# A change to a kernel

A Trainium2 kernel in Tile for eight cores. Each change is traced through the code before it is run; then its result is given, and at the end why.

## The inputs

From the reference program:

~~~python
D_MODEL = 2048
BATCH = 1
SEQ = 512
DEPTH = 1
EPS = 1e-6
HEAD_DIM = 128
GLA_HEADS = 4
GLA_DK = 64
GLA_DV = 128
GLA_GATE_RANK = 16
GLA_TAU = 16.0
GLA_CHUNK = 64
DIL_HEADS = 12
DIL_PATTERNS = ((128, 1), (512, 4), (2048, 16))
ROPE_THETA = 500000.0
ROPE_DIM = HEAD_DIM // 4
MASK_VALUE = -1e30
PEER_HEADS = 8
PEER_NKEYS = 128
PEER_NEXPERTS = PEER_NKEYS * PEER_NKEYS
PEER_QDIM = 256
PEER_TOPK = 16
PEER_TOKEN_BLOCK = 128
GLA_QK_W = GLA_HEADS * GLA_DK
GLA_V_W = GLA_HEADS * GLA_DV
DIL_W = DIL_HEADS * HEAD_DIM
MIX_W = GLA_V_W + DIL_W
IN_SPLITS = (GLA_QK_W, GLA_QK_W, GLA_V_W, GLA_GATE_RANK, GLA_GATE_RANK, GLA_V_W, DIL_W, DIL_W, DIL_W)
IN_W = sum(IN_SPLITS)
kernel_name = 'hybrid_gla_dilated_peer_encoder'
_drawn_inputs = setup_float32
def setup_float32(seed: int = 0) -> dict:
    key = jax.random.key(0)
    ks = jax.random.split(key, 16)
    f32 = jnp.float32
    def nrm(k, shape, scale):
        return jax.random.normal(k, shape, f32) * scale
    def gain(k, shape):
        return 1.0 + 0.02 * jax.random.normal(k, shape, f32)
    L = DEPTH
    return {
        'x': nrm(ks[0], (BATCH, SEQ, D_MODEL), 1.0),
        'norm1_g': gain(ks[1], (L, D_MODEL)),
        'w_in': nrm(ks[2], (L, D_MODEL, IN_W), D_MODEL ** -0.5),
        'gla_up_f': nrm(ks[3], (L, GLA_GATE_RANK, GLA_QK_W), GLA_GATE_RANK ** -0.5),
        'gla_bias_f': nrm(ks[4], (L, GLA_QK_W), 0.1),
        'gla_up_b': nrm(ks[5], (L, GLA_GATE_RANK, GLA_QK_W), GLA_GATE_RANK ** -0.5),
        'gla_bias_b': nrm(ks[6], (L, GLA_QK_W), 0.1),
        'gla_out_g': gain(ks[7], (L, GLA_V_W)),
        'q_norm_g': gain(ks[8], (L, HEAD_DIM)),
        'k_norm_g': gain(ks[9], (L, HEAD_DIM)),
        'w_out': nrm(ks[10], (L, MIX_W, D_MODEL), MIX_W ** -0.5),
        'norm2_g': gain(ks[11], (L, D_MODEL)),
        'peer_w_query': nrm(ks[12], (L, D_MODEL, PEER_HEADS * PEER_QDIM), D_MODEL ** -0.5),
        'peer_sub_keys': nrm(ks[13], (L, PEER_HEADS, 2, PEER_NKEYS, PEER_QDIM // 2), (PEER_QDIM // 2) ** -0.5),
        'peer_down': nrm(ks[14], (L, PEER_NEXPERTS, D_MODEL), D_MODEL ** -0.5),
        'peer_up': nrm(ks[15], (L, PEER_NEXPERTS, D_MODEL), PEER_HEADS ** -0.5),
    }
def setup_float32(seed=0):
    import zlib
    import numpy as np
    out = dict(_drawn_inputs(seed))
    spreads = {}
    factors = {'gla_bias_f': 3.024,
     'gla_bias_b': 2.943,
     'gla_out_g': 12.24,
     'q_norm_g': 6.661,
     'k_norm_g': 5.796,
     'norm2_g': 10.897}
    for name, (base, spread) in spreads.items():
        noise = np.random.default_rng([zlib.crc32(name.encode()), seed]).standard_normal(out[name].shape)
        drawn = base * np.exp(spread * noise) if base else spread * noise
        out[name] = jnp.asarray(drawn.astype(out[name].dtype))
    for name, factor in factors.items():
        out[name] = (out[name] * factor).astype(out[name].dtype)
    return out
def setup_inputs():
    return {k: jnp.asarray(v).astype(jnp.bfloat16) for k, v in setup_float32(0).items()}
~~~

## The kernel

This version passes the check below. Parts that the changes do not touch are left out, as marked.

~~~python
import numpy as np
from concourse import mybir
import concourse.bass as bass
BF, F16, F32 = mybir.dt.bfloat16, mybir.dt.float16, mybir.dt.float32
U16, I32 = mybir.dt.uint16, mybir.dt.int32
AL = mybir.AluOpType
AF = mybir.ActivationFunctionType
AX = mybir.AxisListType
EPS = 1e-6
DBG = []
def input_shard_spec():
    e = ("core_a", "core_b", "hbm")
    return {
        "norm2_g": (None, e),
        "w_out": (None, None, e),
        "peer_w_query": (None, None, e),
        "peer_sub_keys": (None, e, None, None, None),
    }
def _consts():
    a = np.arange(128)
    ident = np.eye(128)
    d = a[:, None] - (np.arange(896)[None, :] - 384)
    c = (abs(d) <= 64) * 1.0 + ((d % 4 == 0) & (abs(d) <= 256)) + (d % 16 == 0)
    T = np.where(c > 0, np.log(np.maximum(c, 1e-9)), -1e30)
# ... lines 25 to 31 left out
    ang = np.arange(512, dtype=np.float32)[:, None] * inv[None, :].astype(np.float32)
    cs = np.concatenate([np.cos(ang), np.sin(ang)], 1).reshape(4, 128, 32).transpose(1, 0, 2).reshape(128, 128)
    iota = np.broadcast_to(np.arange(128)[None], (128, 128))
    band = np.zeros((128, 240))
# ... lines 36 to 38 left out
    dg = np.tile(np.eye(16), (8, 1))
# ... lines 40 to 43 left out
    for S_ in range(8):
        for a_ in range(16):
            perm[a_:128:32, S_, 16 * S_ + a_] = 1
    return perm.reshape(128, 1024).astype(np.float16), c16, np.ascontiguousarray(cs).astype(np.float32), T.astype(np.float32), gla, masks
def kernel(tc, ins, outs):
    nc = tc.nc
    V, S, G, PE = nc.vector, nc.scalar, nc.gpsimd, nc.tensor
    x = ins["x"][0]
    w_in = ins["w_in"][0]
    out = outs[0][0]
    pid = nc.partition_id()
    groups = [list(range(8))]
    cp, c16, ccs, cT, cg, cm = _consts()
    def allx(dst, src, pat, kind):
        with tc.collective(replica_groups=groups, shared_outs=[dst], sems=1) as cc:
            (r,) = cc.sems
            inc = cc.remote_dma_broadcast_einops(dst, src, remote_sem=r, **{kind: pat})
            cc.wait_inc(r, inc, acquire=[dst])
    AG = "R p f -> S p R f"
    AA = "R p S f -> S p R f"
    P = tc.sbuf_pool(name="P", bufs=1)
    PS = tc.psum_pool(name="ps", bufs=8)
    with P as p, PS as ps:
        def bank(shape=(128, 512), dt=F32, name="bk"):
            return ps.tile(list(shape), dt, name=name, tag="b")
        cons = p.tile([128, 512], F16, name="cons")
        id16, iota16, band16, dg16 = cons[:, 0:128], cons[:, 128:256], cons[:, 256:496], cons[:, 496:512]
        ident = p.tile([128, 128], F32, name="ident")
        cs = p.tile([128, 128], F32, name="cs")
        idb = p.tile([128, 128], BF, name="idb")
        mhalf = p.tile([128, 32], F32, name="mhalf")
        V.memset(mhalf[:], -0.5)
        rows = p.tile([16, 128], BF, name="rows")
        rows2 = p.tile([8, 128], BF, name="rows2")
        gcols = p.tile([128, 32], F32, name="gcols")
        rs1 = p.tile([128, 4], F32, name="rs1")
        mixT = p.tile([128, 2, 512], F16, name="mixT")
        wo = p.tile([128, 16, 256], BF, name="wo", tag="wo")
        wq = p.tile([128, 16, 256], BF, name="wq", tag="wq")
        xc = p.tile([128, 4, 256], BF, name="xc", tag="xc")
        keys = p.tile([128, 2, 128], BF, name="keys")
        keysT = p.tile([128, 2, 128], F16, name="keysT")
        wt = [p.tile([128, 16, 512], BF, name=f"dT{i}", tag="wt", bufs=4) for i in range(2)]
        rt = [p.tile([128, 4, 2048], BF, name=f"rt{i}", tag="wt", bufs=4) for i in range(2)]
        V_MULT = AL.mult
        with tc.sbuf_pool(name="E", bufs=1) as e:
            xhT = e.tile([128, 16, 512], BF, name="xhT")
            wA = e.tile([128, 16, 512], BF, name="wA")
            wB = e.tile([128, 16, 288], BF, name="wB")
            X = tc.sbuf_pool(name="X", bufs=1)
            xp = X.__enter__()
            xt = [xp.tile([128, 2048], BF, name=f"xt{i}") for i in range(4)]
# ... lines 96 to 100 left out
            def wload(dst, c0, n):
                nc.sync.dma_start(out=dst, in_=w_in[:, bass.ds(c0, n)].rearrange("(k p) c -> p k c", p=128))
            isd = ((pid >> 1) | (pid >> 2)) & 1
            T = e.tile([128, 896], F32, name="T")
            gc = e.tile([128, 516], F32, name="gc")
            mk = e.tile([128, 2, 128], I32, name="mk")
            ub = e.tile([128, 2, 2, 64], BF, name="ub")
            gq = e.tile([128, 2, 32], BF, name="gq")
            V.memset(ub[:], 0.0)
            for kq in range(4):
                for c0, off, n in ((0, pid * 128 + isd * (pid * 128 + 1056), 128), (128, pid * 128 + 256 + isd * (pid * 128 + 2336), 128), (256, pid * 0 + 1024, 32)):
                    nc.sync.dma_start(out=wB[:, 4 * kq:4 * kq + 4, c0:c0 + n], in_=w_in[512 * kq:512 * kq + 512, bass.ds(off, n)].rearrange("(k p) c -> p k c", p=128))
            for kq in range(4):
                for c0, off in ((0, pid * 256 + 512 + isd * 672), (128, pid * 256 + 640 + isd * 2080)):
                    nc.sync.dma_start(out=wA[:, 4 * kq:4 * kq + 4, c0:c0 + 128], in_=w_in[512 * kq:512 * kq + 512, bass.ds(off, 128)].rearrange("(k p) c -> p k c", p=128))
            nc.sync.dma_start(out=gq[:, 0, :], in_=ins["q_norm_g"][0:1, 0:32].to_broadcast([128, 32]))
            nc.sync.dma_start(out=gq[:, 1, :], in_=ins["k_norm_g"][0:1, 0:32].to_broadcast([128, 32]))
            nc.sync.dma_start(out=cs[:], in_=nc.inline_tensor(ccs, name="c_cs")[:, :])
            wload(wA[:, :, 256:512], pid * 256 + 1056 + isd * 3072, 256)
            for i, n in enumerate(("f", "b")):
                nc.sync.dma_start(out=ub[16 * i:16 * i + 16, :, i, :], in_=ins["gla_up_" + n][0][:, bass.ds((pid & 1) * 128, 128)].rearrange("r (h c) -> r h c", h=2))
                nc.sync.dma_start(out=ub[32:33, :, i, :], in_=ins["gla_bias_" + n][0:1, bass.ds((pid & 1) * 128, 128)].rearrange("r (h c) -> r h c", h=2))
            nc.sync.dma_start(out=rows2[0:2, :], in_=ins["norm2_g"][0].rearrange("(k p) -> k p", p=128))
            nc.sync.dma_start(out=rows2[2:3, :], in_=ins["q_norm_g"][0:1, :])
            nc.sync.dma_start(out=rows2[3:4, :], in_=ins["k_norm_g"][0:1, :])
            nc.sync.dma_start(out=rows2[4:6, :], in_=ins["gla_out_g"][0:1, bass.ds((pid & 1) * 256, 256)].rearrange("o (k p) -> (o k) p", p=128))
            nc.sync.dma_start(out=gc[:], in_=nc.inline_tensor(cg, name="c_g")[:, :])
            nc.sync.dma_start(out=mk[:], in_=nc.inline_tensor(cm, name="c_m")[:, :].rearrange("p (a b) -> p a b", a=2))
            nc.sync.dma_start(out=T[:], in_=nc.inline_tensor(cT, name="c_T")[:, :])
            dn, up = ins["peer_down"][0], ins["peer_up"][0]
            for i in range(2):
                nc.sync.dma_start_transpose(wt[i][:, :, :], dn[bass.ds(pid * 2048 + i * 512, 512), :])
            nc.sync.dma_start(out=wo[:], in_=ins["w_out"][0].rearrange("(k p) c -> p k c", p=128))
            nc.sync.dma_start(out=xc[:], in_=x[:, bass.ds(pid * 256, 256)].rearrange("(n p) c -> p n c", p=128))
            nc.sync.dma_start(out=keys[:], in_=ins["peer_sub_keys"][0, 0].rearrange("c k d -> k c d"))
            def rload(i):
                for q in range(4):
                    nc.sync.dma_start(out=rt[i][:, q, :], in_=dn[bass.ds(pid * 2048 + 1024 + i * 512 + q * 128, 128), :])
            rload(0)
            V.tensor_copy(out=ident[:], in_=id16)
            V.tensor_copy(out=idb[:], in_=id16)
            ss = e.tile([128, 8], F32, name="ss")
            m1 = e.tile([128, 4], F32, name="m1")
            rs = e.tile([128, 16], F32, name="rs")
            xn = [xp.tile([128, 2048], F16, name=f"xn{i}") for i in range(3)]
            gb = bank([128, 32], BF, name="gb")
            PE.transpose(gb[:, 0:16], rows[0:16, :], idb[0:16, 0:16])
            V.tensor_copy(out=gcols[:, 0:16], in_=gb[:, 0:16])
            for tt in range(4):
                for hf in range(2):
                    tb = bank([128, 8, 128], BF, name="tb")
                    for k in range(8):
                        PE.transpose(tb[:, k, :], xt[tt][:, (8 * hf + k) * 128:(8 * hf + k + 1) * 128], idb[:])
                    (S.copy if hf else V.tensor_copy)(out=xhT[:, 8 * hf:8 * hf + 8, tt * 128:(tt + 1) * 128], in_=tb[:])
            w16B, w16A = wB[:].bitcast(F16), wA[:].bitcast(F16)
            for k in range(16):
                (G if k % 4 == 3 else V).tensor_scalar(out=w16B[:, k, :], in0=wB[:, k, :], scalar1=gcols[:, k:k + 1], scalar2=None, op0=AL.mult)
            for tt in range(4):
                if tt % 2 == 0:
                    S.activation(out=xn[tt // 2][:], in_=xt[tt][:], func=AF.Square, accum_out=ss[:, tt:tt + 1])
                else:
                    V.tensor_tensor_reduce(out=xn[2][:], in0=xt[tt][:], in1=xt[tt][:], scale=1.0, scalar=0.0,
                                           op0=AL.mult, op1=AL.add, accum_out=ss[:, tt:tt + 1])
            V.tensor_scalar(out=m1[:], in0=ss[:, 0:4], scalar1=1.0 / 2048, scalar2=EPS, op0=AL.mult, op1=AL.add)
            G.tensor_tensor(out=rs1[:], in0=m1[:], in1=mhalf[:, 0:4], op=AL.pow)
            V.tensor_scalar(out=rs[:, 4:8], in0=m1[:], scalar1=EPS, scalar2=None, op0=AL.mult)
            V.tensor_copy(out=rs[:, 0:4], in_=rs1[:])
            V.tensor_scalar(out=rs[:, 8:12], in0=rs1[:], scalar1=0.125, scalar2=None, op0=AL.mult)
            V.tensor_scalar(out=rs[:, 12:16], in0=rs1[:], scalar1=0.5, scalar2=None, op0=AL.mult)
            for k in range(16):
                V.tensor_scalar(out=w16A[:, k, 0:256], in0=wA[:, k, 0:256], scalar1=gcols[:, k:k + 1], scalar2=None, op0=AL.mult)
            def gain(ks):
                for k in ks:
                    if k % 2:
                        V.tensor_scalar(out=w16A[:, k, 256:512], in0=wA[:, k, 256:512], scalar1=gcols[:, k:k + 1], scalar2=None, op0=AL.mult)
                    else:
                        S.activation(out=w16A[:, k, 256:512], in_=wA[:, k, 256:512], func=AF.Copy, scale=gcols[:, k:k + 1])
            X.__exit__(None, None, None)
            def proj(w, n0, n1):
                acc = [bank(name="acc") for _ in range(4)]
                def step(k):
                    for tt in range(4):
                        PE.matmul(acc[tt][:, 0:n1 - n0], lhsT=xhT[:, k, tt * 128:(tt + 1) * 128], rhs=w[:, k, n0:n1], start=(k == 0), stop=(k == 15))
                def row(tt):
                    for k in range(16):
                        PE.matmul(acc[tt][:, 0:n1 - n0], lhsT=xhT[:, k, tt * 128:(tt + 1) * 128], rhs=w[:, k, n0:n1], start=(k == 0), stop=(k == 15))
                return acc, step, row
            with tc.If(pid < 2) as cmp:
                with tc.manual_schedule():
                    gla(tc, nc, bank, proj, xhT, w16A, w16B, rs, gain, id16, ident, gc, mk, ub, gcols, rows2, idb, mixT, mhalf)
            with cmp.Else():
                with tc.manual_schedule():
                    dil(tc, nc, bank, proj, xhT, w16A, w16B, rs, gain, id16, cs, T, gq, gcols, rows2, idb, mixT, mhalf)
        with tc.sbuf_pool(name="L", bufs=1) as l:
            mx = l.tile([128, 8, 1024], F16, name="mx", tag="mx")
            for i in range(2):
                V.tensor_copy(out=mx[:, i, 0:4], in_=wt[i][:, 15, 508:512])
            allx(mx[:], mixT[:].rearrange("p h t -> p (h t)"), AG, "repeat")
            V.tensor_copy(out=rt[1][:, :, 0:1], in_=mx[:, 0:4, 0:1])
            V.tensor_copy(out=wq[:, 0:4, 0:1], in_=mx[:, 0:4, 0:1])
            rload(1)
            nc.sync.dma_start(out=wq[:], in_=ins["peer_w_query"][0].rearrange("(k p) c -> p k c", p=128))
            wu = wo[:, 0:2, :].rearrange("p a b -> p (a b)")
            def warm(n):
                sb = bank(name="wm")
                for _ in range(n):
                    PE.matmul(sb[:], lhsT=idb[:], rhs=wu, start=True, stop=True)
            def flip(i):
                t = l.tile([128, 16, 512], BF, name=f"dT{2 + i}", tag="gAB"[0:2] + "AB"[i])
                wt.append(t)
                for q in range(4):
                    for hf in range(2):
                        fbk = bank([128, 8, 128], BF, name="fl")
                        for k in range(8):
                            PE.transpose(fbk[:, k, :], rt[i][:, q, (8 * hf + k) * 128:(8 * hf + k + 1) * 128], idb[:])
                        (S.copy if hf else V.tensor_copy)(out=t[:, 8 * hf:8 * hf + 8, q * 128:(q + 1) * 128], in_=fbk[:])
            flip(0)
            x1 = l.tile([128, 4, 256], F32, name="x1")
            s1 = l.tile([128, 4], F32, name="s1")
            V.tensor_scalar(out=s1[:], in0=rs1[:], scalar1=1.0, scalar2=None, op0=AL.min)
            z = l.tile([128, 4, 256], F16, name="z", tag="z")
            zj = l.tile([128, 4, 256], F16, name="zj", tag="z2")
            ymine = l.tile([128, 1032], F16, name="ymine", tag="ym")
            sq = l.tile([128, 4], F32, name="sq")
            yT = bank([128, 2, 512], F16, name="yT")
            kt = bank([128, 2, 128], BF, name="kt")
            for c in range(2):
                PE.transpose(kt[:, c, :], keys[:, c, :], idb[:])
            V.tensor_copy(out=keysT[:], in_=kt[:])
            for tt in range(4):
# ... lines 231 to 236 left out
                if tt > 0:
                    for m in range(2):
                        PE.transpose(yT[:, m, (tt - 1) * 128:tt * 128], z[:, tt - 1, m * 128:(m + 1) * 128], id16)
            for m in range(2):
                PE.transpose(yT[:, m, 384:512], z[:, 3, m * 128:(m + 1) * 128], id16)
            V.tensor_scalar(out=ymine[:, 1024:1028], in0=sq[:], scalar1=1.0 / 256, scalar2=None, op0=AL.mult)
            V.scalar_tensor_tensor(out=ymine[:, 1028:1032], in0=sq[:], scalar=1.0 / 256, in1=ymine[:, 1024:1028], op0=AL.mult, op1=AL.subtract)
            V.tensor_scalar(out=ymine[:, 0:512], in0=yT[:, 0, :], scalar1=gcols[:, 16:17], scalar2=None, op0=AL.mult)
            S.activation(out=ymine[:, 512:1024], in_=yT[:, 1, :], func=AF.Copy, scale=gcols[:, 17:18])
            ya = l.tile([128, 8, 1032], F16, name="ya", tag="ya")
            allx(ya[:], ymine[:], AG, "repeat")
# ... lines 248 to 250 left out
            def upload(i):
                u = p.tile([128, 4, 2048], BF, name=f"up{i}", tag="wt", bufs=4)
                upt[i] = u
                V.tensor_copy(out=u[:, :, 0:1], in_=(ijg[:, 0, 0:4].unsqueeze(2) if i < 2 else ya[:, 0:4, 0:1]))
                for q in range(4):
                    e0 = i * 512 + q * 128
                    nc.sync.dma_start(out=u[:, q, :], in_=up[bass.ds(pid * 2048 + e0, 128), :])
            upload(2)
            upload(3)
            rho = l.tile([128, 4], F32, name="rho")
            sqa = l.tile([128, 8, 4], F32, name="sqa")
            s2 = l.tile([128, 4], F32, name="s2")
# ... lines 263 to 266 left out
            V.scalar_tensor_tensor(out=rho[:], in0=rho[:], scalar=1.0 / 8, in1=s2[:], op0=AL.mult, op1=AL.add)
            G.tensor_tensor(out=rho[:], in0=rho[:], in1=mhalf[:, 0:4], op=AL.pow)
            qT = l.tile([128, 2, 512], F16, name="qT", tag="ym")
            sc = l.tile([128, 4, 2, 128], F32, name="sc", tag="sc")
            rhob = l.tile([128, 512], F32, name="rhob", tag="z2")
# ... lines 272 to 289 left out
            act = [l.tile([128, 384], F16, name=f"act{i}") for i in range(16)]
            def down(n):
                i = (n + 8) % 16
                db = bank(name="db")
                for k in range(16):
                    PE.matmul(db[:, 0:384], lhsT=wt[i // 4][:, k, (i % 4) * 128:(i % 4) * 128 + 128], rhs=ya[:, k // 2, (k % 2) * 512:(k % 2) * 512 + 384], start=(k == 0), stop=(k == 15))
                S.activation(out=act[i][:], in_=db[:, 0:384], func=AF.Gelu_apprx_tanh)
            ms = tc.manual_schedule()
            ms.__enter__()
            v16 = l.tile([128, 4, 2, 16], F32, name="v16")
            i16 = l.tile([128, 4, 2, 16], U16, name="i16")
            cand = l.tile([128, 4, 256], F32, name="cand", tag="cand")
            bs = l.tile([128, 4, 16], F32, name="bs")
            bp = l.tile([128, 4, 16], U16, name="bp")
            gd = l.tile([128, 4, 16], F32, name="gd")
            gs = l.tile([128, 4], F32, name="gs")
            ij = l.tile([128, 2, 4, 16], U16, name="ij")
            ijf = l.tile([128, 2, 4, 16], F16, name="ijf")
            i16f = l.tile([128, 4, 2, 16], F16, name="i16f")
            sel = l.tile([128, 4, 16], F32, name="sel")
            pay = l.tile([128, 4, 96], F16, name="pay")
            pm = l.tile([128, 8, 48], F16, name="pm")
            pm3 = l.tile([128, 8, 16], F16, name="pm3")
# ... lines 313 to 315 left out
            cmx = l.tile([128, 16, 32], F16, name="cmx")
            G.memset(cmx[:], 0.0)
            perm = p.tile([128, 8, 128], F16, name="perm", tag="xc")
            nc.sync.dma_start(out=perm[:], in_=nc.inline_tensor(cp, name="c_p")[:, :].rearrange("p (a b) -> p a b", a=8))
            def top16(vals, idx, src):
                V.max(out=vals[:, 0:8], in_=src)
                V.max_index(out=idx[:, 0:8], in_max=vals[:, 0:8], in_values=src)
                V.match_replace(out=src, in_to_replace=vals[:, 0:8], in_values=src, imm_value=-1e30)
                V.max(out=vals[:, 8:16], in_=src)
                V.max_index(out=idx[:, 8:16], in_max=vals[:, 8:16], in_values=src)
            def topk(tt):
                for m in range(2):
                    top16(v16[:, tt, m, :], i16[:, tt, m, :], sc[:, tt, m, :])
                V.tensor_tensor(out=cand[:, tt, :].rearrange("p (a b) -> p a b", b=16),
                                in0=v16[:, tt, 0, :].unsqueeze(2).to_broadcast([128, 16, 16]),
                                in1=v16[:, tt, 1, :].unsqueeze(1).to_broadcast([128, 16, 16]), op=AL.add)
                top16(bs[:, tt, :], bp[:, tt, :], cand[:, tt, :])
            def decode(t0, t1):
# ... lines 334 to 342 left out
                for m in range(2):
                    oh = l.tile([128, 64, 16], F16, name="oh", tag="z", bufs=1)
# ... lines 345 to 355 left out
            iota8 = l.tile([128, 128, 8], F16, name="iota8", tag="z2")
# ... lines 357 to 359 left out
            yrep = l.tile([128, 8, 2, 8, 16], F16, name="yrep", tag="gr")
            for m in range(2):
                G.tensor_copy(out=yrep[:, :, m], in_=ya[:, :, bass.ds(pid * 16 + (m * 512 + 384), 16)].unsqueeze(2).to_broadcast([128, 8, 8, 16]))
            for i in range(3):
                down(i)
            pT = bank([128, 128], F16, name="pT3")
            PE.transpose(pT[0:96, :], pay[:, 3, :], id16)
            V.tensor_copy(out=pm3[0:96], in_=pT[0:96, :].rearrange("p (s a) -> p s a", a=16))
            pr3 = l.tile([128, 8, 16], F16, name="pr3")
            allx(pr3[:], pm3[:], AA, "rearrange")
            gpy = l.tile([128, 8192], F16, name="gpy", tag="mx")
            ybig = gpy[:, 6144:8192]
            for c in range(4):
                yp = bank([128, 4, 128], name="yp")
                for k in range(4):
                    kk = 4 * c + k
                    PE.matmul(yp[:, k, :], lhsT=yrep[:, kk // 2, kk % 2].rearrange("p r a -> p (r a)"), rhs=id16, start=True, stop=True)
                S.copy(out=ybig[:, c * 512:(c + 1) * 512], in_=yp[:].rearrange("p a b -> p (a b)"))
            down(3)
            topk(0)
            px = bank([128, 96], name="px")
            PE.matmul(px[:], lhsT=pr3[0:96].rearrange("p r a -> p (r a)"), rhs=id16[0:96, 0:96], start=True, stop=True)
            gat = l.tile([128, 96], F32, name="gat")
            idx = l.tile([128, 16], I32, name="idx")
            V.tensor_copy(out=gat[:], in_=px[:])
            V.scalar_tensor_tensor(out=idx[:], in0=gat[:, 0:16], scalar=128.0, in1=gat[:, 32:48], op0=AL.mult, op1=AL.add)
            pre = l.tile([128, 16], F32, name="pre")
            gel = l.tile([128, 16], F32, name="gel")
            gD, ugs = {}, {}
            def fetch(g):
                gt4 = l.tile([128, 4, 2048], BF, name="gt4", tag="gA" + "AB"[g % 2])
                for a in range(4 * g, 4 * g + 4):
                    gD[a] = gt4[:, a % 4, :]
                    G.indirect_dma_start(gD[a], None, dn, bass.IndirectOffsetOnAxis(ap=idx[:, a:a + 1], axis=0))
            def dots(g, lo=0, hi=4):
                for a in range(4 * g + lo, 4 * g + hi):
                    pv = gD[a].bitcast(F16)
                    V.tensor_tensor(out=pv, in0=gD[a], in1=ybig, op=AL.mult)
                    S.activation(out=pv, in_=pv, func=AF.Copy, accum_out=pre[:, a:a + 1])
            def gate(g):
                gs4 = slice(4 * g, 4 * g + 4)
                S.activation(out=gel[:, gs4], in_=pre[:, gs4], func=AF.Gelu_apprx_tanh)
                V.tensor_tensor(out=gel[:, gs4], in0=gel[:, gs4], in1=gat[:, 64 + 4 * g:68 + 4 * g], op=AL.mult)
                V.tensor_tensor(out=cmx[:, gs4, 0:16], in0=dg16.unsqueeze(1).to_broadcast([128, 4, 16]), in1=gel[:, gs4].unsqueeze(2).to_broadcast([128, 4, 16]), op=AL.mult)
            def rows_up(g):
                ut = [p.tile([128, 2, 2048], BF, name="ug" + t, tag=t) for t in ("wo", "wq")]
                ugs[g] = [ut[n // 2][:, n % 2, :] for n in range(4)]
                if g > 0:
                    rows_up2(g, 0, 4)
            def rows_up2(g, lo, hi):
                for n in range(lo, hi):
                    G.indirect_dma_start(ugs[g][n], None, up, bass.IndirectOffsetOnAxis(ap=idx[:, 4 * g + n:4 * g + n + 1], axis=0))
            fetch(0)
# ... lines 413 to 419 left out
            for tt in range(3):
                PE.transpose(pT[0:96, tt * 128:(tt + 1) * 128], pay[:, tt, :], id16)
            V.tensor_copy(out=pm[0:96].rearrange("p s (t a) -> p t s a", a=16), in_=pT[0:96, :].rearrange("p (t s a) -> p t s a", s=8, a=16))
            pr = l.tile([128, 8, 48], F16, name="pr")
            allx(pr[:], pm[:], AA, "rearrange")
            rows_up(0)
            rows_up2(0, 0, 2)
            dots(0, 0, 2)
            down(11)
            xb = [bank([128, 48], F32, name="xb") for _ in range(3)]
            for q in range(3):
                for r in range(8):
                    PE.matmul(xb[q][:], lhsT=band16[32 * q:32 * q + 16, 112 - 16 * r:240 - 16 * r], rhs=pr[32 * q:32 * q + 16, r, :], start=(r == 0), stop=(r == 7))
            ijg = l.tile([128, 3, 48], F16, name="ijg")
            for q in range(3):
                V.tensor_copy(out=ijg[:, q, :], in_=xb[q][:])
            upload(0)
            gm = gpy[:, 0:6144].rearrange("p (t s i a) -> p t s i a", t=3, s=8, i=16)
            gr = l.tile([128, 3, 8, 256], F16, name="gr", tag="gr")
            def gtok(q):
                o2 = [l.tile([128, 128, 8], F16, name="oh2", tag=((("ym", "z") if q % 2 else ("oi", "oj"))[n])) for n in range(2)]
                for n in (1, 0):
                    V.tensor_tensor(out=o2[n][:], in0=iota8[:], in1=ijg[:, n, q * 8:q * 8 + 8].unsqueeze(1).to_broadcast([128, 128, 8]), op=AL.is_equal)
                V.tensor_tensor(out=o2[0][:], in0=o2[0][:], in1=ijg[:, 2, q * 8:q * 8 + 8].unsqueeze(1).to_broadcast([128, 128, 8]), op=AL.mult)
                for hf in range(2):
                    gk = bank([128, 4, 128], F32, name="gk")
                    for a in range(4):
                        t = 4 * hf + a
                        PE.matmul(gk[:, a, :], lhsT=o2[1][:, :, t], rhs=o2[0][:, :, t], start=True, stop=True)
                    a0 = q % 2 * 8 + 4 * hf
                    S.copy(out=gm[:, q // 2, :, :, a0:a0 + 4].rearrange("p s i a -> p a (s i)"), in_=gk[:])
            def gx(t):
                allx(gr[:, t], gm[:, t].rearrange("p s i a -> p s (i a)"), AA, "rearrange")
            def cmul(tt):
                grv = gr[:, tt].rearrange("p r (i a) -> p i r a", a=16)
                for i in range(16):
                    av = act[i][:, tt * 128:(tt + 1) * 128].rearrange("p (r a) -> p r a", a=16)
                    V.tensor_tensor(out=av, in0=av, in1=grv[:, i], op=AL.mult)
            down(12)
            gtok(0)
            gtok(1)
            gx(0)
            rows_up2(0, 2, 4)
            down(13)
            gtok(2)
            gtok(3)
            gx(1)
            down(14)
            gtok(4)
            gtok(5)
            gx(2)
            dots(0, 2, 4)
            fetch(2)
            down(15)
            upload(1)
            cmul(0)
            gate(0)
            dots(1)
            po2 = gpy[:, 0:4096].rearrange("p (n f) -> p n f", n=2)
            xch = l.tile([128, 4, 8, 256], F16, name="xch", tag="ya")
            pq2 = xch[:, 0:2]
            oa2 = xch[:, 2:4].bitcast(BF)
            def finish(tt, n):
                fb = bank(name="fb")
                for r in range(8):
                    PE.matmul(fb[:, 0:256], lhsT=(perm[:, r, :] if tt == 3 else id16), rhs=pq2[:, n % 2, r, :], start=(r == 0), stop=(r == 7))
                om = l.tile([128, 256], BF, name="om", tag="om", bufs=2)
                V.tensor_tensor(out=om[:], in0=fb[:, 0:256], in1=x1[:, tt, :], op=AL.add)
                oa = oa2[:, n % 2]
                allx(oa, om[:], AG, "repeat")
                nc.sync.dma_start(out=out[tt * 128:(tt + 1) * 128, :], in_=oa.rearrange("p r f -> p (r f)"))
            def tail(h, ph):
                fb = bank(name="fb")
                for r in range(8):
                    PE.matmul(fb[:, 0:128], lhsT=id16, rhs=ph[:, r, :], start=(r == 0), stop=(r == 7))
                om = l.tile([128, 256], BF, name="om", tag="om", bufs=2)
                V.tensor_tensor(out=om[:, 0:128], in0=fb[:, 0:128], in1=x1[:, 2, h * 128:(h + 1) * 128], op=AL.add)
                oa = oa2[:, 1].rearrange("p r f -> p (r f)")[:, h * 1024:(h + 1) * 1024].rearrange("p (r f) -> p r f", r=8)
                allx(oa, om[:, 0:128], AG, "repeat")
                nc.sync.dma_start(out=out[256:384, :].rearrange("p (r h f) -> p h r f", h=2, r=8)[:, h], in_=oa)
            def send(n):
                allx(pq2[:, n % 2], po2[:, n % 2].rearrange("p (s f) -> p s f", s=8), AA, "rearrange")
            gbk = [bank(name="gb") for _ in range(4)]
            def gup(g):
                for c in range(4):
                    for q in range(4):
                        PE.matmul(gbk[c][32 * q:32 * q + 32, :], lhsT=cmx[:, 4 * g + q, :], rhs=ugs[g][q][:, c * 512:(c + 1) * 512], start=(g == 0), stop=(g == 3))
            ub = [bank(name="ub") for _ in range(4)]
            def mm0(n, c):
                i = (n + 8) % 16
                PE.matmul(ub[c][:], lhsT=act[i][:, 0:128], rhs=upt[i // 4][:, i % 4, c * 512:(c + 1) * 512], start=(n == 0), stop=(n == 15))
            for i in range(12):
                for c in range(4):
                    mm0(i, c)
                if i == 7:
                    gup(0)
                    rows_up(1)
                    fetch(3)
            cmul(1)
            for c in range(4):
                for i in range(12, 16):
                    mm0(i, c)
                V.tensor_copy(out=po2[:, 0, c * 512:(c + 1) * 512], in_=ub[c][:])
            send(0)
            gate(1)
            dots(2)
            dots(3)
            gate(2)
            for c in range(4):
                ub = bank(name="ub")
                for i in range(16):
                    PE.matmul(ub[:], lhsT=act[i][:, 128:256], rhs=upt[i // 4][:, i % 4, c * 512:(c + 1) * 512], start=(i == 0), stop=(i == 15))
                V.tensor_copy(out=po2[:, 1, c * 512:(c + 1) * 512], in_=ub[:])
                if c == 0:
                    gup(1)
                    rows_up(2)
                if c == 1:
                    gate(3)
                    finish(0, 0)
                if c == 3:
                    gup(2)
                    rows_up(3)
            send(1)
            cmul(2)
            pv2 = [po2[:, 1, h * 1024:(h + 1) * 1024] for h in range(2)]
            for c in range(4):
                ub = bank(name="ub")
                h, j = c // 2, c % 2
                for i in range(16):
                    PE.matmul(ub[:], lhsT=act[i][:, 256:384], rhs=upt[i // 4][:, i % 4, :].rearrange("p (s h f) -> p h s f", s=8, h=2)[:, h, 4 * j:4 * j + 4, :], start=(i == 0), stop=(i == 15))
                if c == 0:
                    finish(1, 1)
                if c == 1:
                    gup(3)
                    for cc in range(4):
                        (S.copy if cc % 2 else V.tensor_copy)(out=po2[:, 0, cc * 512:(cc + 1) * 512], in_=gbk[cc][:])
                    send(2)
                if c == 2:
                    finish(3, 2)
                (S.copy if c % 2 else V.tensor_copy)(out=pv2[h][:, j * 512:(j + 1) * 512], in_=ub[:])
                if c % 2 == 1:
                    ph = pq2[:, 1].rearrange("p r f -> p (r f)")[:, h * 1024:(h + 1) * 1024].rearrange("p (r f) -> p r f", r=8)
                    allx(ph, pv2[h].rearrange("p (s f) -> p s f", s=8), AA, "rearrange")
                    if h == 1:
                        tail(0, pha)
                        tail(1, ph)
                    pha = ph
            ms.__exit__(None, None, None)
def dil(tc, nc, bank, proj, xhT, wA, wB, rs, gain, id16, cs, T, gq, gcols, rows2, idb, mixT, mhalf):
    V, S, G, PE = nc.vector, nc.scalar, nc.gpsimd, nc.tensor
    with tc.sbuf_pool(name="D", bufs=1) as d:
        tab = d.tile([128, 2, 4, 4, 16], F32, name="tab")
        csv = cs.rearrange("p (t c) -> p t c", c=32)
        for q in range(2):
            for n, (go, co) in enumerate(((0, 0), (16, 16), (16, 0), (0, 16))):
                G.tensor_tensor(out=tab[:, q, n], in0=csv[:, :, co:co + 16], in1=gq[:, q, go:go + 16].unsqueeze(1).to_broadcast([128, 4, 16]), op=AL.mult)
        v = d.tile([128, 4, 256], F16, name="v")
        gp = d.tile([128, 2], F32, name="gp")
        qn = [d.tile([128, 4, 2, 128], F16, name=f"qn{h}") for h in range(2)]
        ss = d.tile([128, 2, 2, 4], F32, name="ss2")
        qkT = d.tile([128, 2, 2, 512], F16, name="qkT")
        pT = [d.tile([128, 4, 512], F16, name=f"pT{h}") for h in range(2)]
        mxx = d.tile([128, 8, 4], F32, name="mxx")
        acc, tbs, pps = {}, {}, {}
        def row(n, w, c0, tt):
            if tt % 2 == 0:
                acc[n, tt // 2] = bank([128, 2, 256], name="acc")
            for k in range(16):
                PE.matmul(acc[n, tt // 2][:, tt % 2, :], lhsT=xhT[:, k, tt * 128:(tt + 1) * 128], rhs=w[:, k, c0:c0 + 256], start=(k == 0), stop=(k == 15))
        def parts(h, pr):
            if h == 0:
                return [(j, j + 1, accs[2 * pr + j][:, 0:256].unsqueeze(1)) for j in range(2)]
            return [(0, 2, acc[h, pr][:])]
        def norm(h, pr):
            sqj = d.tile([128, 4, 128], F32, name="sqj", tag="sqj", bufs=2)
            sq2 = sqj[:].rearrange("p (t b) e -> p t (b e)", t=2)
            for j0, j1, a in parts(h, pr):
                S.activation(out=sq2[:, j0:j1], in_=a, func=AF.Square)
            sv = ss[:, h, pr, :]
            V.tensor_reduce(out=sv, in_=sqj[:], axis=AX.X, op=AL.add)
            V.scalar_tensor_tensor(out=sv.rearrange("p (t q) -> p t q", t=2), in0=sv.rearrange("p (t q) -> p t q", t=2), scalar=1.0 / 128, in1=rs[:, 4 + 2 * pr:6 + 2 * pr].unsqueeze(2).to_broadcast([128, 2, 2]), op0=AL.mult, op1=AL.add)
            G.tensor_tensor(out=sv, in0=sv, in1=mhalf[:, 0:4], op=AL.pow)
        def rope(h, pr):
            sv = ss[:, h, pr, :]
# ... lines 604 to 609 left out
            r = [d.tile([128, 2, 2, 16], F32, name=f"r{n}", tag=f"r{n}", bufs=2) for n in range(4)]
# ... lines 611 to 614 left out
        def flipqk(h, pr):
            if pr == 0:
                tbs[h] = bank([128, 2, 512], F16, name="tb2")
            for tt in (2 * pr, 2 * pr + 1):
                for q in range(2):
                    PE.transpose(tbs[h][:, q, tt * 128:(tt + 1) * 128], qn[h][:, tt, q, :], id16)
        def evac(h):
            V.tensor_scalar(out=qkT[:, 0, h, :], in0=tbs[h][:, 0, :], scalar1=gp[:, 0:1], scalar2=None, op0=AL.mult)
            S.activation(out=qkT[:, 1, h, :], in_=tbs[h][:, 1, :], func=AF.Copy, scale=gp[:, 1:2])
        sbs = {}
        def mm(i):
            h, qt = i // 4, i % 4
            sbs[i] = sb = bank(name="sb2")
            PE.matmul(sb[:], lhsT=qkT[:, 0, h, qt * 128:(qt + 1) * 128], rhs=qkT[:, 1, h, :], start=True, stop=True)
        def soft(i):
            sb, qt = sbs[i], i % 4
            s = d.tile([128, 512], F32, name="s", tag="s", bufs=4)
            V.tensor_tensor_reduce(out=s[:], in0=sb[:], in1=T[:, 384 - 128 * qt:896 - 128 * qt], scale=1.0, scalar=-3e38, op0=AL.add, op1=AL.max, accum_out=mxx[:, i, 0:1])
            V.tensor_scalar(out=mxx[:, i, 1:2], in0=mxx[:, i, 0:1], scalar1=-1.0, scalar2=None, op0=AL.mult)
            pps[i] = d.tile([128, 512], F16, name="pp", tag="pp", bufs=6)
            S.activation(out=pps[i][:], in_=s[:], func=AF.Exp, bias=mxx[:, i, 1:2], accum_out=mxx[:, i, 2:3])
        def trans(i):
            h, qt = i // 4, i % 4
            pp = pps[i]
            V.reciprocal(out=mxx[:, i, 3:4], in_=mxx[:, i, 2:3])
            V.tensor_scalar(out=pp[:], in0=pp[:], scalar1=mxx[:, i, 3:4], scalar2=None, op0=AL.mult)
            tb = bank([128, 4, 128], F16, name="tb3")
            for k in range(4):
                PE.transpose(tb[:, k, :], pp[:, k * 128:(k + 1) * 128], id16)
            S.copy(out=pT[h][:, :, qt * 128:(qt + 1) * 128], in_=tb[:])
        def pv(h):
            ob = bank(name="ob")
            for k in range(4):
                PE.matmul(ob[:], lhsT=v[:, k, h * 128:(h + 1) * 128], rhs=pT[h][:, k, :], start=(k == 0), stop=(k == 3))
            V.tensor_copy(out=mixT[:, h, :], in_=ob[:])
        def vout(pr):
            for j in range(2):
                tt = 2 * pr + j
                S.activation(out=v[:, tt, :], in_=acc[2, pr][:, j, :], func=AF.Copy, scale=rs[:, tt:tt + 1])
        accs, step, _ = proj(wB, 0, 256)
        for k in range(16):
            step(k)
# ... lines 657 to 665 left out
        gb2 = bank([128, 32], BF, name="gb2")
        PE.transpose(gb2[:, 0:6], rows2[0:6, :], idb[0:6, 0:6])
        V.tensor_copy(out=gcols[:, 16:22], in_=gb2[:, 0:6])
        V.tensor_scalar(out=gp[:, 0:1], in0=gcols[:, 18:19], scalar1=128 ** -0.5, scalar2=None, op0=AL.mult)
        V.tensor_copy(out=gp[:, 1:2], in_=gcols[:, 19:20])
        V.memset(gp[0:32, 0:1], 128 ** -0.5)
        V.memset(gp[0:32, 1:2], 1.0)
        gain(range(16))
        evac(0)
        norm(1, 0)
# ... lines 676 to 714 left out
def gla(tc, nc, bank, proj, xhT, wA, wB, rs, gain, id16, ident, gc, mk, ub, gcols, rows2, idb, mixT, mhalf):
    V, S, G, PE = nc.vector, nc.scalar, nc.gpsimd, nc.tensor
    with tc.sbuf_pool(name="Gl", bufs=1) as d:
        og = d.tile([128, 2], F32, name="og")
        v = d.tile([128, 4, 256], F16, name="v")
        sr = d.tile([128, 4, 256], F16, name="sr")
        q = d.tile([128, 4, 128], F32, name="q")
        k = d.tile([128, 4, 128], F32, name="k")
        gd = d.tile([128, 4, 32], F16, name="gd")
        gdT = d.tile([128, 512], F16, name="gdT")
        PT = d.tile([128, 4, 2, 128], F16, name="PT")
        st = d.tile([128, 2, 8, 128], F16, name="st")
# ... lines 727 to 731 left out
        stR = d.tile([128, 8, 2, 128], F16, name="stR")
        G.memset(stR[:, 0], 0.0)
        acc, step, row = proj(wB, 0, 288)
        for n in range(16):
            step(n)
        for tt in range(4):
            V.tensor_scalar(out=gd[:, tt, :], in0=acc[tt][:, 256:288], scalar1=rs[:, tt:tt + 1], scalar2=None, op0=AL.mult)
        for tt in range(4):
            S.activation(out=q[:, tt, :], in_=acc[tt][:, 0:128], func=AF.Copy, scale=rs[:, 8 + tt:9 + tt])
            V.tensor_scalar(out=k[:, tt, :], in0=acc[tt][:, 128:256], scalar1=rs[:, tt:tt + 1], scalar2=None, op0=AL.mult)
        bk = {}
        def vrow(n, c0, tt):
            if tt % 2 == 0:
                bk[n, tt // 2] = bank([128, 2, 256], name="vr")
            for kk in range(16):
                PE.matmul(bk[n, tt // 2][:, tt % 2, :], lhsT=xhT[:, kk, tt * 128:(tt + 1) * 128], rhs=wA[:, kk, c0:c0 + 256], start=(kk == 0), stop=(kk == 15))
        def vout(pr):
            for j in range(2):
                tt = 2 * pr + j
                V.tensor_scalar(out=v[:, tt, :], in0=bk[0, pr][:, j, :], scalar1=rs[:, tt:tt + 1], scalar2=None, op0=AL.mult)
        vrow(0, 0, 0)
        gt = bank([128, 512], F16, name="gt")
        for tt in range(4):
            PE.transpose(gt[0:32, tt * 128:(tt + 1) * 128], gd[:, tt, :], id16)
        V.tensor_copy(out=gdT[0:32, :], in_=gt[0:32, :])
        gain(range(8))
        vrow(0, 0, 1)
        la = d.tile([128, 4, 256], F32, name="la")
# ... lines 760 to 766 left out
        ab = d.tile([128, 2, 2, 256], F32, name="ab")
# ... lines 768 to 772 left out
        for t2 in range(2):
            V.scalar_tensor_tensor(out=la[:, 2 * t2:2 * t2 + 2, :].rearrange("p t c -> p (t c)"), in0=lbs[t2][:].rearrange("p t c -> p (t c)"), scalar=0.0, in1=ab[:, t2].rearrange("p t c -> p (t c)"), op0=AL.min, op1=AL.subtract)
        gain(range(8, 16))
        vrow(0, 0, 2)
        vrow(0, 0, 3)
# ... lines 778 to 780 left out
        qT = d.tile([128, 2, 512], F32, name="qT")
        kT = d.tile([128, 2, 512], F32, name="kT")
        q16 = d.tile([128, 2, 512], F16, name="q16")
        kst = d.tile([128, 4, 2, 2, 64], F16, name="kst")
        eb = d.tile([128, 4, 3, 2, 2, 64], F32, name="eb")
        f3 = "p h d c -> p (h d c)"
        qi = d.tile([128, 4, 2, 2, 64], F32, name="qi")
        ki = d.tile([128, 4, 2, 2, 64], F32, name="ki")
# ... lines 789 to 801 left out
        th = d.tile([128, 4, 256], F32, name="th")
        def silu(tt):
            rb = bk[1, tt // 2][:, tt % 2, :]
            S.activation(out=th[:, tt, :], in_=rb, func=AF.Tanh, scale=rs[:, 12 + tt:13 + tt])
            V.scalar_tensor_tensor(out=sr[:, tt, :], in0=th[:, tt, :], scalar=1.0, in1=rb, op0=AL.add, op1=AL.mult)
        cum(0)
        cum(1)
        gb2 = bank([128, 32], BF, name="gb2")
        PE.transpose(gb2[:, 0:6], rows2[0:6, :], idb[0:6, 0:6])
        V.tensor_copy(out=gcols[:, 16:22], in_=gb2[:, 0:6])
        V.tensor_scalar(out=og[:], in0=gcols[:, 20:22], scalar1=0.5, scalar2=None, op0=AL.mult)
        vrow(1, 256, 1)
        silu(0)
# ... lines 815 to 817 left out
        def flip(tt):
            tb = bank([128, 4, 128], F32, name="tbq")
            for h in range(2):
                PE.transpose(tb[:, h, :], qi[:, tt, h].rearrange("p d c -> p (d c)"), ident[:])
                PE.transpose(tb[:, 2 + h, :], ki[:, tt, h].rearrange("p d c -> p (d c)"), ident[:])
            V.tensor_copy(out=qT[:, :, tt * 128:(tt + 1) * 128], in_=tb[:, 0:2, :])
            S.copy(out=kT[:, :, tt * 128:(tt + 1) * 128], in_=tb[:, 2:4, :])
            S.copy(out=q16[:, :, tt * 128:(tt + 1) * 128], in_=tb[:, 0:2, :])
        def intra(tt):
            for dd in range(2):
                sb = bank([128, 2, 128], F32, name="sbg")
                for h in range(2):
                    PE.matmul(sb[:, h, :], lhsT=kT[dd * 64:dd * 64 + 64, h, tt * 128:(tt + 1) * 128], rhs=qT[dd * 64:dd * 64 + 64, h, tt * 128:(tt + 1) * 128], start=True, stop=True)
                V.copy_predicated(out=PT[:, tt], mask=mk[:, dd, :].unsqueeze(1).to_broadcast([128, 2, 128]), data=sb[:])
        def scan(n):
            for h in range(2):
                V.scalar_tensor_tensor(out=stR[:, n + 1, h, :], in0=stR[:, n, h, :], scalar=dec[:, h, n:n + 1], in1=ibs[h, n % 2][:, n // 2, :], op0=AL.mult, op1=AL.add)
            G.tensor_copy(out=st[0:64, :, n + 1, :], in_=stR[0:64, n + 1])
            S.copy(out=st[64:128, :, 6 - n, :], in_=stR[64:128, n + 1])
# ... lines 837 to 843 left out
        dec = d.tile([128, 2, 8], F32, name="dec")
# ... lines 845 to 870 left out
        on = d.tile([128, 4, 2, 128], F16, name="on")
        so = d.tile([128, 4, 2], F32, name="so")
        obs = []
        def outp(tt):
            ob = bank([128, 2, 128], F32, name="obg")
            obs.append(ob)
            for h in range(2):
                PE.matmul(ob[:, h, :], lhsT=PT[:, tt, h, :], rhs=v[:, tt, h * 128:(h + 1) * 128], start=True, stop=False)
                for j in range(2):
                    n = 2 * tt + j
                    PE.matmul(ob[64 * j:64 * j + 64, h, :], lhsT=q16[:, h, n * 64:n * 64 + 64], rhs=st[:, h, n, :], start=False, stop=True)
            for h in range(2):
                oj = d.tile([128, 128], F32, name="oj2", tag="oj2", bufs=4)
                S.activation(out=oj[:], in_=ob[:, h, :], func=AF.Square, accum_out=so[:, tt, h:h + 1])
        def factor(pr):
            sp = so[:, 2 * pr:2 * pr + 2, :]
            V.tensor_scalar(out=sp, in0=sp, scalar1=1.0 / 128, scalar2=EPS, op0=AL.mult, op1=AL.add)
            sf = sp.rearrange("p t h -> p (t h)")
            G.tensor_tensor(out=sf, in0=sf, in1=mhalf[:, 0:4], op=AL.pow)
        def scale(pr):
            sp = so[:, 2 * pr:2 * pr + 2, :]
            V.tensor_tensor(out=sp, in0=sp, in1=rs[:, 2 * pr:2 * pr + 2].unsqueeze(2).to_broadcast([128, 2, 2]), op=AL.mult)
            for h in range(2):
                for tt in (2 * pr, 2 * pr + 1):
                    V.scalar_tensor_tensor(out=on[:, tt, h, :], in0=obs[tt][:, h, :], scalar=so[:, tt, h:h + 1], in1=sr[:, tt, h * 128:(h + 1) * 128], op0=AL.mult, op1=AL.mult)
# ... lines 896 to 906 left out
        for h in range(2):
            tb = bank([128, 512], F16, name="tbo")
            for tt in range(4):
                PE.transpose(tb[:, tt * 128:(tt + 1) * 128], on[:, tt, h, :], id16)
            if h:
                S.activation(out=mixT[:, h, :], in_=tb[:], func=AF.Copy, scale=og[:, h:h + 1])
            else:
                V.tensor_scalar(out=mixT[:, h, :], in0=tb[:], scalar1=og[:, h:h + 1], scalar2=None, op0=AL.mult)
~~~

## The check

Each version is built for the chip and then run in the instruction-level simulator with its race detector on. The run must end, and the outputs must be finite and agree with the reference within bounds. A version can fail by a data race, a semaphore race, a deadlock, NaN or inf, wrong values, a read of memory that it has not written, or a refusal by the build. The simulator fills memory that was never written with NaN and refuses most reads of bytes that still belong to an earlier tile. Tile gives a tile its slot at its first write; tiles of one tag take their slots in the order in which the code first writes them, while other ready work may be reordered; a deadlock over slots is found when the kernel is built.

## Change 1, to the kernel above

~~~diff
--- before.py
+++ after.py
@@ -185,12 +185,12 @@
                     for k in range(16):
                         PE.matmul(acc[tt][:, 0:n1 - n0], lhsT=xhT[:, k, tt * 128:(tt + 1) * 128], rhs=w[:, k, n0:n1], start=(k == 0), stop=(k == 15))
                 return acc, step, row
-            with tc.If(pid < 2) as cmp:
+            with tc.If(pid > 1) as cmp:
+                with tc.manual_schedule():
+                    dil(tc, nc, bank, proj, xhT, w16A, w16B, rs, gain, id16, cs, T, gq, gcols, rows2, idb, mixT, mhalf)
+            with cmp.Else():
                 with tc.manual_schedule():
                     gla(tc, nc, bank, proj, xhT, w16A, w16B, rs, gain, id16, ident, gc, mk, ub, gcols, rows2, idb, mixT, mhalf)
-            with cmp.Else():
-                with tc.manual_schedule():
-                    dil(tc, nc, bank, proj, xhT, w16A, w16B, rs, gain, id16, cs, T, gq, gcols, rows2, idb, mixT, mhalf)
         with tc.sbuf_pool(name="L", bufs=1) as l:
             mx = l.tile([128, 8, 1024], F16, name="mx", tag="mx")
             for i in range(2):
@@ -450,9 +450,10 @@
                     S.copy(out=gm[:, q // 2, :, :, a0:a0 + 4].rearrange("p s i a -> p a (s i)"), in_=gk[:])
             def gx(t):
                 allx(gr[:, t], gm[:, t].rearrange("p s i a -> p s (i a)"), AA, "rearrange")
-            def cmul(tt):
+            def cmul(tt, lo=0, hi=16):
                 grv = gr[:, tt].rearrange("p r (i a) -> p i r a", a=16)
-                for i in range(16):
+                for n in range(lo, hi):
+                    i = (n + 8) % 16
                     av = act[i][:, tt * 128:(tt + 1) * 128].rearrange("p (r a) -> p r a", a=16)
                     V.tensor_tensor(out=av, in0=av, in1=grv[:, i], op=AL.mult)
             down(12)
@@ -468,11 +469,12 @@
             gtok(4)
             gtok(5)
             gx(2)
+            cmul(0, 0, 15)
             dots(0, 2, 4)
             fetch(2)
             down(15)
+            cmul(0, 15, 16)
             upload(1)
-            cmul(0)
             gate(0)
             dots(1)
             po2 = gpy[:, 0:4096].rearrange("p (n f) -> p n f", n=2)
@@ -534,12 +536,12 @@
                     gup(1)
                     rows_up(2)
                 if c == 1:
-                    gate(3)
                     finish(0, 0)
                 if c == 3:
                     gup(2)
                     rows_up(3)
             send(1)
+            gate(3)
             cmul(2)
             pv2 = [po2[:, 1, h * 1024:(h + 1) * 1024] for h in range(2)]
             for c in range(4):
@@ -556,12 +558,12 @@
                     send(2)
                 if c == 2:
                     finish(3, 2)
+                    tail(0, pha)
                 (S.copy if c % 2 else V.tensor_copy)(out=pv2[h][:, j * 512:(j + 1) * 512], in_=ub[:])
                 if c % 2 == 1:
                     ph = pq2[:, 1].rearrange("p r f -> p (r f)")[:, h * 1024:(h + 1) * 1024].rearrange("p (r f) -> p r f", r=8)
                     allx(ph, pv2[h].rearrange("p (s f) -> p s f", s=8), AA, "rearrange")
                     if h == 1:
-                        tail(0, pha)
                         tail(1, ph)
                     pha = ph
             ms.__exit__(None, None, None)
~~~

### Trace

1. Hunks in order.
 - (a) `tc.If(pid < 2)` becomes `tc.If(pid > 1)`, with the `dil` and `gla` bodies exchanged. It touches pools D and Gl, PSUM tag "b", and `mixT`.
 - (b) `cmul` gains `lo, hi` and visits `act[(n + 8) % 16]`.
 - (c) `cmul(0)` is split: 0 to 15 before `dots(0, 2, 4)`, and 15 to 16 after `down(15)` and before `upload(1)`. It touches `act`, `gr[:, 0]` and tag "wt".
 - (d) `gate(3)` moves from c == 1 of the second output loop to after `send(1)`. It touches `gel`, `cmx[:, 12:16]`.
 - (e) `tail(0, pha)` moves from c == 3 to c == 2 of the last loop. It touches one bank, `om` (bufs=2), `oa2[:, 1]`, `pq2[:, 1]` and rows 256:384 of `out`.

2. Branch condition. For pid = 0 and 1, `pid > 1` is false, so the Else runs `gla`. For pid 2 to 7 it is true, so `dil` runs. The original gave `gla` to 0 and 1 and `dil` to the others, so the partition of cores is identical. Arguments match the signatures: `dil(... id16, cs, T, gq, ...)` and `gla(... id16, ident, gc, mk, ub, ...)`. Neither printed branch contains an `allx`, so no peer waits inside a branch. Parts of `dil` and `gla` are left out, but the diff does not alter them. Both bodies end by writing `mixT[:, h, :]` (in `dil` through `pv`), which the AG exchange reads afterwards.

3. Does either branch need a bank or buffer created by the other? `bk`, `acc` and `tbs` are created inside the function that uses them, and pools D and Gl are opened and closed by their own `with`. `X.__exit__` precedes both branches. No printed tile crosses from one to the other.

4. `cmul` index. n = 0 gives i = 8, n = 7 gives 15, n = 8 gives 0, n = 14 gives 6, n = 15 gives 7. The full range 0 to 15 covers each i once, and both `act[i]` and `grv[:, i]` use the same i. So `cmul(1)` and `cmul(2)` with defaults do the same sixteen products in another order.

5. Is any `act` multiplied before being produced? `down(n)` writes `act[(n + 8) % 16]`. Before `cmul(0, 0, 15)` the latest call is `down(14)`, writing act[6], the very index of n = 14. Only act[7] is missing, which `down(15)` writes: `S.activation(out=act[i][:], in_=db[:, 0:384], ...)`. The product for n = 15 follows that call. A wrong placement would have let the Gelu overwrite an already scaled act[7]. The bound 15 avoids it.

6. Is `gr[:, 0]` present? `gx(0)` is traced before `down(13)` and ends with `cc.wait_inc(r, inc, acquire=[dst])` on `gr[:, 0]`. Its sources are the `gm[:, 0]` copies of `gtok(0)` and `gtok(1)`. The new vector products wait on it.

7. Could that earlier wait on VectorE close a cycle between cores? Each peer's send for `gx(0)` needs its own `gtok(0)` and `gtok(1)`, which stand before `cmul(0, 0, 15)` on the strict FIFO vector queue. `gx(1)` and `gx(2)` likewise need `gtok(2)` to `gtok(5)`, all earlier. Nothing needed by `gx(0)` sits behind the new products, so this closes.

8. Slots around the split. `fetch(2)` takes tag gAA after `dots(0, 2, 4)`, the last reader of gD[0..3]. The products do not touch it. `upload(1)` needs a "wt" slot: dT1 is last read by `down(15)` (i = 7, `wt[1]`), whose matmuls precede. The vector copy in `upload(1)` reads `ijg` and now follows one more product, which waits only for act[7] and `gr`. That Gelu is on ScalarE and its matmuls read `ya` and `wt[1]`; neither needs up1. No cycle. The first consumer of act, `mm0(0, c)`, comes after all sixteen products of token block 0. Columns 0:128 only are changed, matching `act[i][:, 0:128]`.

9. `gate(3)`. It reads `pre[:, 12:16]`, completed by `dots(3)`, which stands before `gate(2)`. It writes `cmx[:, 12:16, 0:16]`. The first reader is `gup(3)` with `lhsT=cmx[:, 4 * g + q, :]`, indices 12 to 15, at c == 1 of the last loop. The new position, before `cmul(2)`, is still ahead. `gup(2)` at c == 3 reads indices 8 to 11, from `gate(2)`. `finish(0, 0)` uses neither `gel` nor `cmx`, and `gate(3)` uses neither `pq2` nor `po2`.

10. `tail(0, pha)`, by trips.
 - c = 0: h = 0, `finish(1, 1)` reads `pq2[:, 1]`, broadcasts to `oa2[:, 1]` and stores it.
 - c = 1: `gup(3)`, `send(2)`, copy to `pv2[0][:, 512:1024]`, then `allx(ph, pv2[0]...)` and `pha = ph`.
 - c = 2: h = 1, `finish(3, 2)`, then `tail(0, pha)`, then the copy to `pv2[1][:, 0:512]`.
 - c = 3: exchange into the second half, then `tail(1, ph)`.
 The name `pha` is bound at c = 1, and the bytes it names, elements 0 to 1023 of `pq2[:, 1]`, were received by that trip's `allx`. The data is complete: `pv2[0]` holds j = 0 and j = 1.

11. Does the second exchange disturb the first? It writes elements 1024 to 2047 of `pq2[:, 1]`; tail(0) reads 0 to 1023. Outputs also split: `oa2[:, 1]` halves 0:1024 and 1024:2048, and `out` columns by h through the `(r h f)` view. `finish(3, 2)` uses n % 2 = 0, thus `pq2[:, 0]` and `oa2[:, 0]`, untouched by tail.

12. Can a peer's tail(0) broadcast land in `oa2[:, 1]` while this core still stores finish(1)'s rows? Every `allx` declares `shared_outs=[dst]`, and a collective has ready signals that its peers wait for. The store is traced before tail(0)'s collective, so readiness follows the local read of `dst`. The distance shrank: one exchange fewer lies between. The order rests on the declared destination, not on that distance. All cores trace the same collective sequence: finish(3), tail(0), ph1, tail(1), with no pid condition, so their order matches.

13. PSUM at c = 2. The open `ub` bank is filled but unevacuated while finish's `fb` and tail's `fb` are first written. By then `gbk` (4 banks) was copied out at c = 1. Three live banks against 8 slots is room enough. In the second loop, at c == 1, `gbk` plus `ub` plus `fb` is six. Tail's `fb` matmuls use 128 columns of their own bank, with start at r = 0.

14. `om`, bufs=2. Sequence: finish(0), finish(1), finish(3), tail(0), tail(1), unchanged. Tail(0) reuses the slot of finish(1), released when its broadcast has read it. That broadcast depends on nothing at c = 2.

15. Waits at c = 2. PE waits for ph0, sent by each peer at c = 1 from copies already queued there; VectorE then adds `x1[:, 2, 0:128]` and only afterwards copies `ub`. The peers' ph0 sends need no c = 2 copy, and neither do their ready signals for ph0, which follow finish(1)'s reads. PE's c = 3 matmuls wait for a later bank, not for this copy. No ring forms.

16. Weighing. No certain fault was found. The riskiest new access is the earlier remote write into `oa2[:, 1]` by tail(0), closed by `shared_outs=[dst]` in `allx`. Next is the early product over `act`, closed by the bound 15 and `i = (n + 8) % 16`. The remaining doubt is semaphore handling for the reordered collectives, a smaller one. The forecast is that the version passes.

Verdict before the run: it passes the check (chance of passing: 86 in 100).

### Result

The version passed the check.

## Why change 1 passed

A near version read memory that it had not written, or went out of bounds:

~~~text
concourse.bass_interp.WorkerFailure: Worker process crashed during simulation: 3 (exit code 1), 4 (exit code 1), 5 (exit code 1), 6 (exit code 1), 7 (exit code 1), 8 (exit code 1)
Worker 3 raised RuntimeError: Attempt to read data for sbuf tensor act7_1762 (id: 145) accessed memory that's potentially conflicting with
- pp_678 (line 634, id: 80)
(The other workers' errors are in this exception's `raised`, and on stderr.)
~~~

From that version to this one:

~~~diff
--- before.py
+++ after.py
@@ -451,7 +451,8 @@
             def gx(t):
                 allx(gr[:, t], gm[:, t].rearrange("p s i a -> p s (i a)"), AA, "rearrange")
-            def cmul(tt):
+            def cmul(tt, lo=0, hi=16):
                 grv = gr[:, tt].rearrange("p r (i a) -> p i r a", a=16)
-                for i in range(16):
+                for n in range(lo, hi):
+                    i = (n + 8) % 16
                     av = act[i][:, tt * 128:(tt + 1) * 128].rearrange("p (r a) -> p r a", a=16)
                     V.tensor_tensor(out=av, in0=av, in1=grv[:, i], op=AL.mult)
@@ -469,8 +470,9 @@
             gtok(5)
             gx(2)
-            cmul(0)
+            cmul(0, 0, 15)
             dots(0, 2, 4)
             fetch(2)
             down(15)
+            cmul(0, 15, 16)
             upload(1)
             gate(0)
~~~

The split could most easily have broken at act[7]. `down(n)` writes `act[(n + 8) % 16]`. At `cmul(0, 0, 15)` the last traced call is `down(14)`, which wrote act[6], so act[7] has no writer yet. Two parts of the code keep it out together, and neither would do so alone: `i = (n + 8) % 16` puts act[7] at n = 15, and the bound 15 stops before it. `cmul(0, 15, 16)` follows `down(15)`.

The near version called `cmul(0)` whole at the earlier place, with `for i in range(16)`. Its product on act[7] read `in0=av` before the Gelu's first write. The message names act7 as the tensor read and pp as the tile whose bytes were met. `pp` is a softmax tile of `dil`. The two printed differences, the visiting order and the split, remove exactly that read. The rule comes from the stated check: most reads of bytes that still belong to an earlier tile are refused, this one among them.

The other moves also keep their producers first. `gate(3)` still comes after `dots(3)` and before `gup(3)`. `tail(0, pha)` at c == 2 uses the `pha` bound at c == 1, and its `pq2` half is not the one that the second half exchange fills. The inverted `If` gives pid 0 and 1 `gla`, as before.

The trace in hindsight. Step 5 decided it, by finding act[7] the only tile missing and the bound 15 as its guard.

Step 5 is false in "would have let the Gelu overwrite an already scaled act[7]": act[7] had no value to scale, and the run failed at the product's own read.

Step 8 is false in "now follows one more product": before, `upload(1)` preceded all of `cmul(0)`; now its vector copy follows all 16 products, 15 of them before `down(15)`. No cycle results.

Step 12 rested partly on the unprinted ready signals of the collectives. The pass settles, for the simulator, the earlier `tail(0, pha)` exchange and the slot order; the chip is not run. Step 2 touched left-out parts of `dil` and `gla`, which the diff leaves alone.

To carry over. When a loop over per-call results is moved ahead of the last producing call, map each call number to the tile that it writes, here `(n + 8) % 16`, and check that the early part visits only tiles already written.
